# A change to a kernel

A Trainium2 kernel in raw Bass. Each change is traced through the code before it is run; then its result is given, and at the end why.

## The inputs

From the reference program:

~~~python
D_MODEL = 1024
BATCH = 1
SEQ = 512
DEPTH = 2
HEAD_DIM = 64
N_HEADS_A = 6
DILATED_PATTERNS = ((128, 1), (512, 4), (2048, 16))
N_HEADS_B = 6
Q_LORA_RANK = 384
KV_LORA_RANK = 256
QK_NOPE_DIM = 64
QK_ROPE_DIM = 32
V_HEAD_DIM = 64
ROPE_BASE = 10000.0
MLA_Q_BLOCK = 128
N_HEADS_C = 4
GRID_W = 64
NA_ROWS = 8
NA_COLS = 16
NA_COL_BLOCK = 16
NA_COL_SPAN = 32
WIDTH_A = N_HEADS_A * HEAD_DIM
WIDTH_B = N_HEADS_B * V_HEAD_DIM
WIDTH_C = N_HEADS_C * HEAD_DIM
MIX_WIDTH = WIDTH_A + WIDTH_B + WIDTH_C
SPLIT_SIZES = (WIDTH_A, WIDTH_A, WIDTH_A, Q_LORA_RANK, KV_LORA_RANK, QK_ROPE_DIM, WIDTH_C, WIDTH_C, WIDTH_C)
IN_COLS = sum(SPLIT_SIZES)
D_FF = 2816
N_EXPERTS = 8
TOP_K = 2
D_FF_EXPERT = 3584
MOE_BLOCK = 128
RMS_EPS = 1e-6
NEG_INF = -1e30
kernel_name = "hybrid_dilated_mla_neighbourhood_moe_encoder"
_drawn_inputs = setup_inputs
def setup_inputs(seed: int = 0) -> dict:
    key = jax.random.key(seed)
    ks = jax.random.split(key, 24)
    f32 = jnp.float32
    n_dense = (DEPTH + 1) // 2
    n_moe = DEPTH // 2
    res = (2 * DEPTH) ** -0.5
    def normal(k, shape, fan_in, gain=1.0):
        return jax.random.normal(k, shape, f32) * (gain * fan_in ** -0.5)
    def norm_gain(k, shape):
        return 1.0 + 0.02 * jax.random.normal(k, shape, f32)
    return {
        "x": jax.random.normal(ks[0], (BATCH, SEQ, D_MODEL), f32),
        "g_mix": norm_gain(ks[1], (DEPTH, D_MODEL)),
        "w_in": normal(ks[2], (DEPTH, D_MODEL, IN_COLS), D_MODEL),
        "g_q": norm_gain(ks[3], (DEPTH, Q_LORA_RANK)),
        "g_kv": norm_gain(ks[4], (DEPTH, KV_LORA_RANK)),
        "w_uq": normal(ks[5], (DEPTH, Q_LORA_RANK, N_HEADS_B * (QK_NOPE_DIM + QK_ROPE_DIM)), Q_LORA_RANK),
        "w_ukv": normal(ks[6], (DEPTH, KV_LORA_RANK, N_HEADS_B * (QK_NOPE_DIM + V_HEAD_DIM)), KV_LORA_RANK),
        "rpb": 0.1 * jax.random.normal(ks[7], (DEPTH, N_HEADS_C, 2 * NA_ROWS - 1, 2 * NA_COLS - 1), f32),
        "g_out_a": norm_gain(ks[8], (DEPTH, WIDTH_A)),
        "g_out_b": norm_gain(ks[9], (DEPTH, WIDTH_B)),
        "g_out_c": norm_gain(ks[10], (DEPTH, WIDTH_C)),
        "w_o": normal(ks[11], (DEPTH, MIX_WIDTH, D_MODEL), MIX_WIDTH, res),
        "g_ffn": norm_gain(ks[12], (DEPTH, D_MODEL)),
        "w1": normal(ks[13], (n_dense, D_MODEL, D_FF), D_MODEL),
        "w3": normal(ks[14], (n_dense, D_MODEL, D_FF), D_MODEL),
        "w2": normal(ks[15], (n_dense, D_FF, D_MODEL), D_FF, res),
        "w_router": normal(ks[16], (n_moe, D_MODEL, N_EXPERTS), D_MODEL),
        "e_w1": normal(ks[17], (n_moe, N_EXPERTS, D_MODEL, D_FF_EXPERT), D_MODEL),
        "e_w3": normal(ks[18], (n_moe, N_EXPERTS, D_MODEL, D_FF_EXPERT), D_MODEL),
        "e_w2": normal(ks[19], (n_moe, N_EXPERTS, D_FF_EXPERT, D_MODEL), D_FF_EXPERT, res),
        "g_final": norm_gain(ks[20], (D_MODEL,)),
    }
def setup_inputs(seed=0):
    import zlib
    import numpy as np
    out = dict(_drawn_inputs(seed))
    spreads = {}
    factors = {'g_q': 5.59,
     'g_kv': 3.313,
     'g_out_a': 4.992,
     'g_out_b': 4.04,
     'g_out_c': 5.026,
     'g_ffn': 3.173,
     'g_final': 2.965}
    for name, (base, spread) in spreads.items():
        noise = np.random.default_rng([zlib.crc32(name.encode()), seed]).standard_normal(out[name].shape)
        drawn = base * np.exp(spread * noise) if base else spread * noise
        out[name] = __import__('jax').numpy.asarray(drawn.astype(out[name].dtype))
    for name, factor in factors.items():
        out[name] = (out[name] * factor).astype(out[name].dtype)
    return out
~~~

## The kernel

This version passes the check below. Parts that the changes do not touch are left out, as marked.

~~~python
from contextlib import ExitStack
import concourse.bass as bass
from concourse import mybir
F32 = mybir.dt.float32
F32R = mybir.dt.float32r
U32 = mybir.dt.uint32
I32 = mybir.dt.int32
ALU = mybir.AluOpType
ACT = mybir.ActivationFunctionType
AX = mybir.AxisListType
P = 128
SEQ, D, LAYERS = 512, 1024, 2
NT = SEQ // P
ND = D // P
HD = 64
HA, HB, HC = 6, 6, 4
NH = HA + HB + HC
RQ, RKV, ROPE = 384, 256, 32
QKB = HD + ROPE
WA, WB, WC = HA * HD, HB * HD, HC * HD
IN_COLS = 3 * WA + RQ + RKV + ROPE + 3 * WC
COL_QA, COL_KA, COL_VA = 0, WA, 2 * WA
COL_B = 3 * WA
COL_QC = COL_B + RQ + RKV + ROPE
COL_KC, COL_VC = COL_QC + WC, COL_QC + 2 * WC
DB = RQ + RKV + ROPE
DFF = 2816
NE, DFE = 8, 3584
GRID, NAR, NAC = 64, 8, 16
EPS = 1e-6
NEG = -1e30
STRIP = 2 * SEQ - P
UNIT = 2 * P
NU = (2 * SEQ) // UNIT + NE - 1
PADW = 128
RING = 6144
T_ID = 0
T_EPS = T_ID + P
T_COS = T_EPS + 1
T_SIN = T_COS + NT * HB * 16
T_DIST = T_SIN + NT * HB * 16
T_AMASK = T_DIST + STRIP
T_CMASK = T_AMASK + STRIP
T_TRI = T_CMASK + GRID
T_ONES = T_TRI + P
T_UNIT = T_ONES + P
T_E = T_UNIT + NU * NE
T_W = T_E + NE
PAIRS = [("A", 0), ("A", 1), ("A", 2), ("B", 0), ("B", 1), ("B", 2), ("C", 0), ("C", 1)]
STEPS = NH * NT
FT = DFF // P
FE = DFE // P
ARENA = 25472
ROWS = 2 * D
FC = 4
CHUNKS = FE // FC
SLOTS = 7
SLOT = ND * FC * P
PARTS = 3 * CHUNKS
EHS = 4
GIVEN_GU, GIVEN_FREE, GIVEN_Y, GIVEN_TURN = FE, 4, 4, 2
Y_TURNS = {2: (0, 1), 4: (2, 3)}
CLASSES = [128, 132, 136, 140, 144, 148, 152, 156, 160, 168, 176, 184, 192, 208, 224, 256]
HIGH = -(1 << 12)
WS = 3
VS = 3
GROUPS = [(0, WA), (WA, WA + WB), (WA + WB, D)]
CH = DFF // UNIT
SLOPES = [2.0 ** (-8.0 * (h + 1) / HA) for h in range(HA)]
QSCALE = {"A": HD ** -0.5, "B": QKB ** -0.5, "C": HD ** -0.5}
ROT = 6
def front_jobs():
    j = []
    for t in range(NT + 1):
        j += [(("hT", t, i), "AD"[i]) for i in range(2)] if t < NT else []
        j += [(("cb", t - 1, i), "AD"[i]) for i in range(2)] if t else []
    j += [(("v", t, i), "AD"[i]) for t in range(NT) for i in range(2)]
    j += [(("cT", t, i), "AD"[i]) for t in range(NT) for i in range(2)]
    j += [(("qn", t, i), "A") for t in range(NT) for i in range(2)]
    j += [(("kvn", t, i), "D") for t in range(NT) for i in range(2)]
    j += prep_jobs(0)
    j += [(("S", 0), "D"), (("S", 1), "D")]
    for g in range(STEPS):
        if g + 2 < STEPS:
            j.append((("S", g + 2), "X" if PAIRS[(g + 2) // 8][0] == "B" else "D"))
        j.append((("PT", g), "AD"[g % 2]))
        p, k = g // 8, g % 8
        if p + 1 < len(PAIRS):
            j += prep_at(p + 1, k)
    for t in range(NT + 1):
        j += [(("yT", t, i), "AD"[i]) for i in range(2)] if t < NT else []
        j += [(("op", t - 1, 0), "D")] if t else []
    return j
def second_norm_jobs(l):
    j = []
    for t in range(NT + 2):
        j += [(("op", t, 1), "D")] if t < NT else []
        j += [(("h2", t - 1, i), "AD"[i]) for i in range(2)] if 1 <= t <= NT else []
        j += [(("lg", t - 2), "D")] if t >= 2 and l == LAYERS - 1 else []
    return j
def prep_jobs(p):
    if PAIRS[p][0] == "B":
        return [(("qk", p, w, i), "Q") for i in range(2) for w in range(2)]
    return [(("qk", p, w), "Q") for w in (1, 0)]
def prep_at(p, k):
    js = prep_jobs(p)
    at = [1, 2, 3, 4] if len(js) == 4 else [1, 3]
    return [js[at.index(k)]] if k in at else []
HIGH_AT = {1: [(1, 0)], 2: [(1, 1)], 3: [(0, 0), (0, 1)]}
LOW_AT = {1: [(1, 0)], 2: [(1, 1)], 3: [(0, 0)], 4: [(0, 1)]}
def parts_at(p, k, table):
    if PAIRS[p][0] == "B":
        return [name[2:] for name, _ in prep_at(p, k)]
    return table.get(k, [])
def dense_jobs():
    j = [((m, f), "AD"[m == "u"]) for f in range(FT) for m in ("g", "u")]
    j += [(("d", i, t), "D") for i in range(2) for t in range(NT)]
    return j
def moe_front_jobs():
    return [(("lt",), "D"), (("rk",), "D")]
def split_order():
    order = [("w", 0), ("w", 1), ("x", 0), ("w", 2), ("x", 1), ("x", 2), ("x", 3)]
    order += [("w", j) for j in range(WS, 2 * FT)] + [("h", 0), ("v", 0), ("v", 1)]
    for f in range(1, FT):
        order += [("h", f), ("v", f + 1)]
    return order + [("v", n) for n in range(FT + 1, 2 * FT)]
SPLITS = split_order()
def split_of(kind, j):
    return SPLITS.index((kind, j))
# ... lines 130 to 143 left out
    def bank(self, *name):
        return self.at[name] % ROT
    def filled(self, *name):
        return self.at[name] + 1
    def emptied(self, *name):
        return self.nth[self.at[name]]
def trunk(nc, a):
    J = Jobs()
    ctx = ExitStack()
    with ctx:
        def sb(name, cols, dt=F32, rows=P):
            return ctx.enter_context(nc.sbuf_tensor(name, [rows, cols], dt))
        def sem(name):
            return ctx.enter_context(nc.semaphore(name))
        ps = ctx.enter_context(nc.psum_tensor("ps", [P, 8, 512], F32))
        x = sb("x_rows", NT * D)
        hT_at = nc.sbuf_base
        hT = sb("hT", ND * SEQ)
# ... lines 162 to 167 left out
        A0 = sb("attention_arena", ARENA)
        off = [0]
        def part(n):
            s = off[0]
            off[0] += n
            assert off[0] <= ARENA, off[0]
            return A0[:, s:s + n]
# ... lines 175 to 182 left out
        x3 = x[:, :].rearrange("p (t d) -> p t d", t=NT)
# ... lines 184 to 209 left out
        ident = tab[:, T_ID:T_ID + P]
# ... lines 211 to 241 left out
        yrow = A0[:, ROWS:2 * ROWS].rearrange("p (b d) -> p b d", b=2)
# ... lines 243 to 245 left out
        eh = A0[:, at:at + EHS * UNIT].rearrange("p (f s) -> p f s", f=EHS)
        at += EHS * UNIT
        esil = A0[:, at:at + 2 * UNIT].rearrange("p (b s) -> p b s", b=2)
        at += 2 * UNIT
        logitT = A0[0:NE, at:at + SEQ]
        assert at + SEQ <= ARENA and EHS == NT
        h4 = on
        hot = A0[:, at - 2 * UNIT - EHS * UNIT:at - 2 * UNIT].rearrange("p (t s) -> p t s", t=NT)
        XT = hT[:, 0:ND * UNIT].rearrange("p (k s) -> p k s", k=ND)
        back = A0[:, 0:8 * D].rearrange("p (n d) -> p n d", n=2 * NT)
        used = [0]
        def rt(*shape):
            n = 1
            for d in shape:
                n *= d
            v = gains[:, 2 * D + used[0]:2 * D + used[0] + n]
            used[0] += n
            return v.rearrange("p (a b) -> p a b", a=shape[0]) if len(shape) == 2 else v
        logit, top, lot0, lot1, both = (rt(NT, NE) for _ in range(5))
        pick = rt(NT * NE).bitcast(U32).rearrange("p (t e) -> p t e", t=NT)
        rank, hit = rt(NT, NE), rt(NT, NE)
        pickf, slotf = rt(NT, 2), rt(NT, 2)
        gap, eg, den, g0, g1 = (rt(NT) for _ in range(5))
        tile_cnt = rt(NT, NE)
        cnt, more, units, incl, excl, first, tot = (rt(NE) for _ in range(7))
        past, owns, left = rt(NU, NE), rt(NU, NE), rt(NU, NE)
        planf = rt(3 * NU + 2)
        hot_at = rt(NT)
        plan = rt(3 * NU + 2).bitcast(I32)
        slot = rt(NT * 2).bitcast(U32)
        wr = rt(ND * NE).rearrange("p (k e) -> p k e", k=ND)
        rows_dram = nc.dram_tensor("rows_by_slot", [(NU + 2) * UNIT, D], F32).ap()
        y_dram = nc.dram_tensor("results_by_slot", [(NU + 1) * UNIT, D], F32).ap()
        pad_dram = nc.dram_tensor("padded_bias", [GRID, LAYERS * HC * 15, PADW], F32).ap()
        loaded = [sem("ring_loaded_0"), sem("ring_loaded_1")]
        tab_in, gains_in = sem("tables_loaded"), sem("gains_loaded")
        x_in = [sem(f"x_loaded_{t}") for t in range(NT)]
        ident_in, mix_in = sem("identity_loaded"), sem("first_gain_loaded")
# ... lines 284 to 302 left out
        fin_ready, sums_ready = sem("final_rows_ready"), sem("final_sums_ready")
        filled_before, router_in = sem("rows_filled_before_scatter"), sem("router_loaded")
        gates_sub, gates_exp, lots_ready = sem("gate_gap_ready"), sem("gate_exp_done"), sem("lots_ready")
        slots_ready, plan_ready, scattered = sem("slots_ready"), sem("plan_ready"), sem("rows_scattered")
        rows_in, slot_in = sem("unit_rows_loaded"), [sem(f"slot_loaded_{i}") for i in range(SLOTS)]
        turned, turn_out = sem("unit_turns_filled"), sem("unit_turns_emptied")
        gu_filled, e_silu, gu_free = sem("gate_up_filled"), sem("expert_silu_done"), sem("gate_up_banks_given")
        dn_done, y_out, y_stored = sem("down_steps_done"), sem("unit_results_emptied"), sem("results_stored")
        w2_used = sem("slices_of_w2_used")
        gathered = [sem(f"results_gathered_{t}") for t in range(NT)]
        hot_ready = sem("places_in_first_unit_ready")
        final_gain, idle_set = sem("final_gain_loaded"), sem("idle_rows_set")
        entries = []
        def wsrc(ap, c0, n):
            return ap[:, c0:c0 + n].rearrange("(k p) c -> p k c", p=P)
        def entry(key, loads, last):
            entries.append((key, loads, last))
        for l in range(LAYERS):
            w_in, w_uq, w_ukv, w_o = (a[n][l] for n in ("w_in", "w_uq", "w_ukv", "w_o"))
            entry((l, "b"), [(0, 8, DB, wsrc(w_in, COL_B, DB))], (l, "cb", NT - 1, 1))
# ... lines 323 to 347 left out
        def wview(key, i=0):
            n = n_of[key]
            o, k, c, _ = entries[n][1][i]
            s = (n % 2) * RING + o
            return ring[:, s:s + k * c].rearrange("p (k c) -> p k c", k=k)
        def layer_gains(l):
            return [(g_mix, a["g_mix"][l]), (g_ffn, a["g_ffn"][l]),
                    (g_out[:, 0:WA], a["g_out_a"][l]), (g_out[:, WA:WA + WB], a["g_out_b"][l]),
                    (g_out[:, WA + WB:], a["g_out_c"][l]), (g_q, a["g_q"][l]), (g_kv, a["g_kv"][l])]
        NG = 7
        block = ctx.enter_context(nc.Block())
        def parts_free(engine, kind, j):
            if kind == "w" and j >= WS:
                engine.wait_ge(filled, J.filled(0, "gu"[(j - WS) % 2], (j - WS) // 2))
            elif kind == "v" and j < VS:
                engine.wait_ge(filled, J.filled(0, "u", FT - 2 if j < 2 else FT - 1))
            elif kind == "v" and j - VS == FT - 1:
                engine.wait_ge(filled, J.filled(0, "d", 0, NT - 1))
            elif kind == "v":
                engine.wait_ge(w2_used, j - VS + 1 - (j - VS >= FT))
        @block.sync
        def _(sp):
            sp.dma_start(x3[:, 0, :], a["x"][0, 0:P, :]).then_inc(x_in[0], 16)
            sp.dma_start(tab[:, 0:T_COS], a["tables"][:, 0:T_COS]).then_inc(ident_in, 16)
            sp.dma_start(g_mix, a["g_mix"][0].partition_broadcast(P)).then_inc(mix_in, 16)
            sp.dma_start(x3[:, 1, :], a["x"][0, P:2 * P, :]).then_inc(x_in[1], 16)
            for n, (key, loads, last) in enumerate(entries):
                if n >= 2:
                    last_use = entries[n - 2][2]
                    if last_use[0] == "split":
                        sp.wait_ge(low_made, split_of(*last_use[1:]) + 1)
                    else:
                        sp.wait_ge(filled, J.filled(*last_use))
                for (o, k, c, src) in loads:
                    s = (n % 2) * RING + o
                    sp.dma_start(ring[:, s:s + k * c].rearrange("p (k c) -> p k c", k=k), src)\
                        .then_inc(loaded[n % 2], 16)
                if n == 0:
                    for t in range(2, NT):
                        sp.dma_start(x3[:, t, :], a["x"][0, t * P:(t + 1) * P, :]).then_inc(x_in[t], 16)
                    sp.dma_start(tab[:, T_COS:], a["tables"][:, T_COS:]).then_inc(tab_in, 16)
            L = LAYERS - 1
            def load_part(e, p):
                c, m = divmod(p, 3)
                if m < 2:
                    src = a[("e_w1", "e_w3")[m]][0][e][:, c * FC * P:(c + 1) * FC * P].rearrange("(k p) c -> p k c", p=P)
                    sp.dma_start(gate_up[p % SLOTS], src).then_inc(slot_in[p % SLOTS], 16)
                else:
                    src = a["e_w2"][0][e][c * FC * P:(c + 1) * FC * P, :].rearrange("(f p) c -> p f c", p=P)
                    sp.dma_start(down[p % SLOTS], src).then_inc(slot_in[p % SLOTS], 16)
            def slot_used(u, p):
                c, m = divmod(p, 3)
                sp.wait_ge(dn_done if m == 2 else gu_filled, u * FE + (c * FC + FC + GIVEN_GU))
            sp.wait_ge(pv_done, LAYERS * STEPS)
            for p in range(SLOTS - 3):
                load_part(0, p)
            assert n_of[(L, "o", 0)] % 2 == 1
            sp.wait_ge(filled, J.filled(L, "op", NT - 1, 0))
            load_part(0, SLOTS - 3)
            sp.wait_ge(filled, J.filled(L, "op", NT - 1, 1))
            load_part(0, SLOTS - 2)
            load_part(0, SLOTS - 1)
            sp.wait_ge(plan_ready, 1)
            n_units = sp.value_load(plan[0:1, 2 * NU:2 * NU + 1], min_val=1, max_val=NU)
            with sp.Fori(0, NU) as u:
                with sp.If(u < n_units):
                    e = sp.value_load(plan[0:1, bass.ds(u, 1)], min_val=0, max_val=NE - 1)
                    nxt = sp.value_load(plan[0:1, bass.ds(u + 2 * NU + 1, 1)], min_val=0, max_val=NE - 1)
                    for p in range(SLOTS, PARTS):
                        slot_used(u, p - SLOTS)
                        load_part(e, p)
                    with sp.If(u + 1 < n_units):
                        for p in range(SLOTS):
                            slot_used(u, PARTS - SLOTS + p)
                            load_part(nxt, p)
                    sp.sem_inc(idle_set, 16)
                with sp.Else():
                    sp.dma_start(y_dram[bass.ds(u * UNIT + UNIT, UNIT), :], a["x"][0][0:UNIT, :]).then_inc(idle_set, 16)
            for t in range(NT):
                sp.wait_ge(fin_ready, t + 1)
                sp.dma_start(a["out"][0][t * P:(t + 1) * P, :], x3[:, t, :]).then_inc(out_done, 16)
            sp.wait_ge(out_done, 16 * NT)
        @block.gpsimd
        def _(pool):
# ... lines 432 to 444 left out
            for l in range(LAYERS):
                for n in range(HA + HC):
# ... lines 447 to 461 left out
                    else:
# ... lines 463 to 471 left out
                        cm = tab[:, T_CMASK:T_CMASK + GRID].unsqueeze(1).to_broadcast([P, 14, GRID])
                        nc.gpsimd.tensor_tensor(b3, b3, cm, ALU.add).then_inc(strip_ready, 1)
                if l == 0:
                    for i in range((NU + 1) * UNIT // SEQ):
# ... lines 476 to 485 left out
            for t in range(NT):
                for j in range(2):
                    pool.indirect_dma_start(rows_dram, bass.IndirectOffsetOnAxis(ap=slot[:, 2 * t + j:2 * t + j + 1], axis=0),
                                            h4[:, t, :], None).then_inc(scattered, 16)
            pool.wait_ge(plan_ready, 1)
            n_units = pool.value_load(plan[0:1, 2 * NU:2 * NU + 1], min_val=1, max_val=NU)
            pool.wait_ge(scattered, 16 * 2 * NT)
            with pool.Fori(0, NU) as u:
                with pool.If(u < n_units):
                    pool.wait_ge(turned, u * 8 + 4)
                    pool.dma_start(rows, rows_dram[bass.ds(u * UNIT + 2 * UNIT, UNIT), :]
                                   .rearrange("(b p) d -> p b d", p=P)).then_inc(rows_in, 16)
            pool.wait_ge(y_stored, n_units * 16 + 32)
            pool.sem_inc(idle_set, 16)
            pool.wait_ge(idle_set, NU * 16 + 16)
            for t in range(NT):
                for j in range(2):
                    pool.indirect_dma_start(back[:, 2 * t + j, :], None, y_dram,
                                            bass.IndirectOffsetOnAxis(ap=slot[:, 2 * t + j:2 * t + j + 1], axis=0))\
                        .then_inc(gathered[t], 16)
            for t in range(NT):
                pool.wait_ge(gathered[t], 32)
        @block.tensor
        def _(pe):
            pe.wait_ge(ident_in, 16)
            def take(*name):
                n = J.at[name]
                if n >= ROT:
                    pe.wait_ge(emptied[J.who[n - ROT]], J.nth[n - ROT])
                return ps[:, n % ROT, :]
            def arrived(key):
                n = n_of[key]
                pe.wait_ge(loaded[n % 2], full_at[n])
            def emptied_upto(*name):
                pe.wait_ge(emptied[J.who[J.at[name]]], J.emptied(*name))
            def turn(job, srcs):
                b = take(*job)
                for i, s in enumerate(srcs):
                    w = s.shape[1]
                    last = nc.tensor.transpose(b[0:w, i * P:(i + 1) * P], s, ident)
                last.then_inc(filled, 1)
            def rows_times(job, lhsT, w, kt, t, c0, n):
                b = take(*job)
                for k in range(kt):
                    last = nc.tensor.matmul(b[:, 0:n], lhsT[:, k, t * P:(t + 1) * P], w[:, k, c0:c0 + n],
                                            start=(k == 0), stop=(k == kt - 1))
                last.then_inc(filled, 1)
            def cols_times(job, w, c0, ks):
                b = take(*job) if 0 in ks else ps[:, J.bank(*job), :]
                for k in ks:
                    last = nc.tensor.matmul(b[:, :], w[:, k, c0:c0 + P], hT3[:, k, :],
                                            start=(k == 0), stop=(k == ND - 1))
                if ND - 1 in ks:
                    last.then_inc(filled, 1)
            def parts_made(n):
                pe.wait_ge(low_made, n + 1)
                pe.wait_ge(high_made, n + 1)
            def norm_turn(l, name, t):
                rows = h4 if name == "h2" else mixed
                pe.wait_ge(h_ready, (2 * l + (name == "h2")) * NT + t + 1)
                for i in range(2):
                    turn((l, name, t, i), [rows[:, t, (4 * i + k) * P:(4 * i + k + 1) * P] for k in range(4)])
            def turned_rows_stored(l, name, t):
                emptied_upto(l, name, t, 0)
                emptied_upto(l, name, t, 1)
            def prep(l, name, ks=range(ND)):
                p, w = name[1], name[2]
                kind, pp = PAIRS[p]
                if kind == "B":
                    h = 2 * pp + name[3]
                    src = kvn4 if w else qn4
                    turn((l,) + name, [src[:, t, h, 0:QKB] for t in range(NT)])
                    return
                key = (l, "qk" + kind)
                arrived(key)
                cols_times((l,) + name, wview(key), (WA if kind == "A" else WC) * w + P * pp, ks)
            def logits(t):
                turned_rows_stored(LAYERS - 1, "h2", t)
                b = take(LAYERS - 1, "lg", t)
                for k in range(ND):
                    last = nc.tensor.matmul(b[0:NE, 0:P], wr[:, k, :], hT3[:, k, t * P:(t + 1) * P],
                                            start=(k == 0), stop=(k == ND - 1))
                last.then_inc(filled, 1)
# ... lines 569 to 684 left out
                        def product(f, t):
                            v = v_parts[(i * FT + f) % VS]
                            parts = ((hl3[f], 0), (hh3[:, f, :], 1), (hh3[:, f, :], 0))
                            for n, (h, j) in enumerate(parts):
                                last = nc.tensor.matmul(banks[t], h[:, t * P:(t + 1) * P], v[:, j, :],
                                                        start=(f == 0 and n == 0), stop=(f == FT - 1 and n == 2))
                            return last
# ... lines 692 to 719 left out
            nc.tensor.matmul(b[:, 0:NT * NE], tri, every, start=True, stop=True)
            nc.tensor.matmul(b[:, P:P + NT * NE], ones, every, start=True, stop=True).then_inc(filled, 1)
            pe.wait_ge(emptied["D"], J.emptied(l, "rk"))
            for i in range(4):
                pe.wait_ge(turn_out, i - 1 + GIVEN_TURN)
                for k in range(2):
                    for t in range(NT):
# ... lines 727 to 734 left out
            def rows_turned(i):
                for k in range(2):
                    for r in range(2):
                        last = nc.tensor.transpose(ps[:, 6 + i % 2, (2 * k + r) * P:(2 * k + r + 1) * P],
                                                   rows[:, r, (2 * i + k) * P:(2 * i + k + 1) * P], ident)
                last.then_inc(turned, 1)
            def next_rows_turned(u, i):
                pe.wait_ge(rows_in, u * 16 + 16)
                pe.wait_ge(turn_out, u * 8 + (4 + i + 3 + GIVEN_TURN))
                rows_turned(i)
            def results_turned(u, i):
                pe.wait_ge(y_out, u * 4 + GIVEN_Y)
                pe.wait_ge(turn_out, u * 8 + (i + 3 + GIVEN_TURN))
                for r in range(2):
                    for k in range(2):
                        last = nc.tensor.transpose(ps[:, 6 + i % 2, (2 * r + k) * P:(2 * r + k + 1) * P],
                                                   yT[:, 2 * i + k, r * P:(r + 1) * P], ident)
                last.then_inc(turned, 1)
            def part_in(u, p):
                pe.wait_ge(slot_in[p % SLOTS], (u * (PARTS // SLOTS) + (p // SLOTS + 1)) * 16)
            def gate_up_step(u, f, n):
                c, i = divmod(f, FC)
                pe.wait_ge(gu_free, u * FE + (f - 1 + GIVEN_FREE))
                for m in range(2):
                    if i == 0:
                        part_in(u, 3 * c + m)
                    w = gate_up[(3 * c + m) % SLOTS]
                    for k in range(ND):
                        last = nc.tensor.matmul(ps[:, f % 2, m * UNIT:m * UNIT + n], w[:, k, i * P:(i + 1) * P],
                                                XT[:, k, 0:n], start=(k == 0), stop=(k == ND - 1))
                last.then_inc(gu_filled, 1)
            def down_step(u, f, n):
                c, i = divmod(f, FC)
                if i == 0:
                    part_in(u, 3 * c + 2)
                if f == 0:
                    pe.wait_ge(y_out, u * 4 + GIVEN_Y)
                pe.wait_ge(gu_free, u * FE + (f + 1 + GIVEN_FREE))
                w = down[(3 * c + 2) % SLOTS]
                for d in range(ND):
                    at = (d % 2) * UNIT
                    last = nc.tensor.matmul(ps[:, 2 + d // 2, at:at + n], w[:, i, d * P:(d + 1) * P], eh[:, f % EHS, 0:n],
                                            start=(f == 0 and d % 2 == 0), stop=(f == FE - 1), skip_group_check=True)
                last.then_inc(dn_done, 1)
            def unit_body(u, n):
                pe.wait_ge(turn_out, u * 8 + (4 + GIVEN_TURN))
                for f in range(FE):
                    if f == FE - 1:
# ... lines 783 to 797 left out
            def body_of(n):
                return f"unit_of_up_to_{n}"
# ... lines 800 to 813 left out
                    more = f"over_{i + 1}" if i + 2 < len(CLASSES) else body_of(CLASSES[-1])
                    pe.br_lt(held, n + 1, on_true=body_of(n), on_false=more)
            for n in reversed(CLASSES):
                with nc.body(body_of(n), valid_engines=only_pe):
                    u = pe.snap(at_unit, min_val=0, max_val=NU - 1)
                    back = unit_body(u, n)
                    pe.addr_align(256, offset=255, max_nops=0)
                    pe.br("unit_next").branch_hint(back)
            nc.switch_bb("units_done")
            for i in range(4):
                results_turned(n_units, i)
        @block.scalar
        def _(act):
            def bank(*name):
                act.wait_ge(filled, J.filled(*name))
                return ps[:, J.bank(*name), :]
            def copy_out(dst, job, n=512):
                nc.scalar.copy(dst, bank(*job)[:, 0:n]).then_inc(emptied["A"], 1)
            roots = [0, 0]
            def root(n):
                roots[0] += 1
                act.wait_ge(sq_done, roots[0])
                nc.scalar.activation(rms[:, 0:n], ssq[:, 0:n], ACT.Sqrt).then_inc(rms_ready, 1)
            links = [0]
            def square(src, col, scratch=hr[:, 1, :]):
                n = src.shape[1]
                if links[0]:
                    act.wait_ge(act_link, links[0])
                links[0] += 1
                nc.scalar.activation(scratch[:, 0:n], src, ACT.Square, scale=n ** -0.5,
                                     accum_out=ssq[:, col:col + 1]).then_inc(act_link, 1)
            def own_root(c0, c1):
                roots[1] += 1
                act.wait_ge(act_link, links[0])
                nc.scalar.activation(rms[:, c0:c1], ssq[:, c0:c1], ACT.Sqrt, bias=eps).then_inc(rms_ready, 1)
            def x_root(t, *scratch):
                square(x3[:, t, :], t, *scratch)
                own_root(t, t + 1)
            def group(l, i):
                c0, c1 = GROUPS[i]
                act.wait_ge(o_out, l * NH + c1 // HD)
                for t in range(NT):
                    square(on[:, t, c0:c1], 3 * t + i)
            act.wait_ge(ident_in, 16)
            def split(job):
                l, name, t, i = job
                return hT3[:, 4 * i:4 * i + 4, t * P:(t + 1) * P]
# ... lines 861 to 873 left out
            def prep_high(l, p, ks):
                for k in ks:
                    for w, i in parts_at(p, k, HIGH_AT):
                        high_of_head(l, p, w, i)
            def first_norm_turned(l, t):
                if t < NT:
                    copy_out(split((l, "hT", t, 0)), (l, "hT", t, 0))
                if t:
                    copy_out(cn[:, t - 1, 0:RQ], (l, "cb", t - 1, 0), RQ)
            def second_norm_turned(l, t):
                copy_out(split((l, "h2", t, 0)), (l, "h2", t, 0))
                if l == 0:
                    high_part("x", t)
            def high_part(kind, j):
# ... lines 888 to 897 left out
                src = high[:, n % 2] if kind in "xw" else high[:, n % 2].rearrange("p k c -> p (k c)")[:, 0:SEQ]
                nc.scalar.copy(dst, src).then_inc(high_made, 1)
            def expo(l, g):
                h, t = divmod(g, NT)
                act.wait_ge(nmax_ready, l * STEPS + g + 1)
                if l * STEPS + g >= 3:
                    ll, gg = divmod(l * STEPS + g - 3, STEPS)
                    act.wait_ge(filled, J.filled(ll, "PT", gg))
                if t == 0 and l * NH + h >= 2:
                    act.wait_ge(o_out, l * NH + h - 1)
                src = ps[:, J.bank(l, "S", g), :] if PAIRS[h // 2][0] == "B" else sc[:, g % 2, :]
                nc.scalar.activation(pr[:, g % 3, :], src, ACT.Exp, bias=nmx[:, g % 4:g % 4 + 1],
                                     accum_out=ls[:, h % 2, t:t + 1]).then_inc(emptied["X"], 1)
            for l in range(LAYERS):
# ... lines 912 to 934 left out
                for g in range(STEPS):
                    if g % 2 == 0:
                        b = bank(l, "PT", g)
                        if l * STEPS + g >= 2:
                            act.wait_ge(pv_done, l * STEPS + g - 1)
                        nc.scalar.copy(pt[:, 0, :], b).then_inc(emptied["A"], 1)
                    if g + 2 < STEPS:
                        expo(l, g + 2)
# ... lines 943 to 971 left out
            act.wait_ge(gates_sub, 1)
            nc.scalar.activation(eg, gap, ACT.Exp).then_inc(gates_exp, 1)
            act.wait_ge(plan_ready, 1)
            act.sem_inc(turn_out, GIVEN_TURN)
            act.sem_inc(y_stored, 16)
            n_units = act.value_load(plan[0:1, 2 * NU:2 * NU + 1], min_val=1, max_val=NU)
            def rows_out(u, i, before):
                act.wait_ge(turned, u * 8 + (before + i + 1))
                nc.scalar.copy(XT[:, 2 * i:2 * i + 2, :], ps[:, 6 + i % 2, :]).then_inc(turn_out, 1)
            def results_out(u, i):
                act.wait_ge(turned, u * 8 + (4 + i + 1))
                if i == 0:
                    act.wait_ge(y_stored, u * 16 + 16)
                nc.scalar.copy(yrow[:, :, 2 * P * i:2 * P * (i + 1)],
                               ps[:, 6 + i % 2, :].rearrange("p (r c) -> p r c", r=2)).then_inc(turn_out, 1)
                if i == 3:
                    act.wait_ge(turn_out, u * 8 + (8 + GIVEN_TURN))
                    act.dma_start(y_dram[bass.ds(u * UNIT, UNIT), :].rearrange("(b p) d -> p b d", p=P), yrow)\
                        .then_inc(y_stored, 16)
            for i in range(4):
                rows_out(0, i, 0)
            act.wait_ge(scattered, 16 * 2 * NT)
            with act.Fori(0, NU) as u:
                with act.If(u < n_units):
                    for f in range(FE):
                        act.wait_ge(gu_filled, u * FE + (f + 1 + GIVEN_GU))
                        act.wait_ge(gu_free, u * FE + (f - 1 + GIVEN_FREE))
                        nc.scalar.activation(esil[:, f % 2, :], ps[:, f % 2, 0:UNIT], ACT.Silu).then_inc(e_silu, 1)
                        for i in Y_TURNS.get(f, ()):
                            results_out(u, i)
                    for i in range(4):
                        rows_out(u, i, 8)
            for i in range(4):
                results_out(n_units, i)
            for t in range(NT):
                act.wait_ge(sums_ready, t + 1)
                x_root(t)
        @block.vector
        def _(dve):
            links = [0]
            def link(ins):
                links[0] += 1
                ins.then_inc(dve_link, 1)
                dve.wait_ge(dve_link, links[0])
            def bank(*name):
                dve.wait_ge(filled, J.filled(*name))
                return ps[:, J.bank(*name), :]
            def copy_out(dst, job, n=512):
                nc.vector.tensor_copy(dst, bank(*job)[:, 0:n]).then_inc(emptied["D"], 1)
            def square(src, scratch, col, width):
                link(nc.vector.tensor_tensor_reduce(scratch, src, src, 1.0 / width, 0.0, ALU.mult, ALU.add,
                                                    ssq[:, col:col + 1]))
            roots = [0]
            def roots_in(c0, c1):
                roots[0] += 1
                dve.wait_ge(rms_ready, roots[0])
                link(nc.vector.reciprocal(rr[:, c0:c1], rms[:, c0:c1]))
            def inverse(n):
                nc.vector.tensor_scalar(ssq[:, 0:n], ssq[:, 0:n], EPS, None, ALU.add).then_inc(sq_done, 1)
                roots_in(0, n)
            def norm_rows(l, name, gain, ready, between):
                out = h4 if name == "h2" else mixed
                def normed(t):
                    roots_in(t, t + 1)
                    nc.vector.scalar_tensor_tensor(out=out[:, t, :], in0=x3[:, t, :], scalar=rr[:, t:t + 1],
                                                   in1=gain, op0=ALU.mult, op1=ALU.mult).then_inc(h_ready, 1)
                if name == "h2":
                    for t in range(NT + 2):
# ... lines 1040 to 1085 left out
            def prep_low(l, p, ks):
                for k in ks:
                    for w, i in parts_at(p, k, LOW_AT):
                        low_of_head(l, p, w, i)
# ... lines 1090 to 1110 left out
            def head_out(l, h):
                p, i = divmod(h, 2)
                kind, pp = PAIRS[p]
                dve.wait_ge(emptied["X"], l * STEPS + NT * h + NT)
                link(nc.vector.reciprocal(rl[:, h % 2, :], ls[:, h % 2, :]))
                dve.wait_ge(pv_done, l * STEPS + NT * h + NT)
                c = ROPE if kind == "B" else HD * i
                o = ps[:, ROT + h % 2, :].rearrange("p (t c) -> p t c", t=NT)[:, :, c:c + HD]
                r = rl[:, h % 2, :].unsqueeze(2).to_broadcast([P, NT, HD])
                nc.vector.tensor_tensor(on[:, :, h * HD:(h + 1) * HD], o, r, ALU.mult).then_inc(o_out, 1)
            def rotate(x1, x2, cos, sin, n):
                w = [sc_flat[:, i * 384:i * 384 + n * 16].rearrange("p (n c) -> p n c", c=16) for i in range(2)]
                w += [st_flat[:, i * 384:i * 384 + n * 16].rearrange("p (n c) -> p n c", c=16) for i in range(2)]
                for dst, s, f in ((w[0], x1, cos), (w[1], x2, sin), (w[2], x1, sin), (w[3], x2, cos)):
                    last = nc.vector.tensor_tensor(dst, s, f, ALU.mult)
                link(last)
                nc.vector.tensor_tensor(x1, w[0], w[1], ALU.subtract)
                return nc.vector.tensor_tensor(x2, w[2], w[3], ALU.add)
            sc_flat = soft[:, 5 * SEQ:7 * SEQ]
            st_flat = soft[:, 3 * SEQ:5 * SEQ]
            def add_to_x(l, job, t, i):
                xs = x3[:, t, 512 * i:512 * i + 512]
                nc.vector.tensor_tensor(xs, bank(l, *job), xs, ALU.add).then_inc(emptied["D"], 1)
# ... lines 1134 to 1166 left out
            def attention_added(t):
                add_to_x(l, ("op", t, 1), t, 1)
                if l == 0 and t < WS:
                    low_part("w", t)
            def second_norm_between(t):
                if 1 <= t <= NT:
                    copy_out(hT3[:, 4:8, (t - 1) * P:t * P], (l, "h2", t - 1, 1))
                    if l == 0:
                        low_part("x", t - 1)
                if t >= 2 and l == LAYERS - 1:
                    logits_out(t - 2)
            def logits_out(t):
                V.tensor_copy(logitT[:, t * P:(t + 1) * P], bank(LAYERS - 1, "lg", t)[0:NE, 0:P])\
                    .then_inc(emptied["D"], 1)
            tt, V = nc.vector.tensor_tensor, nc.vector
            for l in range(LAYERS):
                def latent(t):
                    copy_out(cn[:, t, RQ:DB], (l, "cb", t, 1), RKV + ROPE)
# ... lines 1185 to 1217 left out
                        nc.vector.tensor_copy(kv[:, :, QKB:160], b[:, :, 1, :]).then_inc(emptied["D"], 1)
# ... lines 1219 to 1236 left out
                        nc.vector.tensor_copy(pt[:, 1, :], b).then_inc(emptied["D"], 1)
# ... lines 1238 to 1282 left out
            link(last)
            tt(gap, top[:, :, 1], top[:, :, 0], ALU.subtract).then_inc(gates_sub, 1)
            link(V.tensor_copy(pickf, pick[:, :, 0:2]))
            eno = tab[:, T_E:T_E + NE].unsqueeze(1).to_broadcast([P, NT, NE])
            for j, lot in enumerate((lot0, lot1)):
                last = tt(lot, eno, pickf[:, :, j:j + 1].to_broadcast([P, NT, NE]), ALU.is_equal)
            link(last)
            tt(both, lot0, lot1, ALU.add).then_inc(lots_ready, 1)
            dve.wait_ge(gates_exp, 1)
            link(V.tensor_scalar(den, eg, 1.0, None, ALU.add))
# ... lines 1293 to 1296 left out
            V.tensor_copy(tile_cnt, b[:, P:P + NT * NE].rearrange("p (t e) -> p t e", t=NT)).then_inc(emptied["D"], 1)
# ... lines 1298 to 1315 left out
            for j, lot in enumerate((lot0, lot1)):
                link(tt(hit, lot, rank, ALU.mult))
                link(V.tensor_reduce(slotf[:, :, j], hit, AX.X, ALU.add))
            V.tensor_scalar(slot, slotf.rearrange("p t j -> p (t j)"), float(UNIT), None, ALU.add).then_inc(slots_ready, 1)
            unit = tab[:, T_UNIT:T_UNIT + NU * NE].rearrange("p (u e) -> p u e", u=NU)
            def over(v):
                return v.unsqueeze(1).to_broadcast([P, NU, NE])
# ... lines 1323 to 1332 left out
            link(V.tensor_scalar(planf[:, NU:2 * NU], planf[:, NU:2 * NU], float(UNIT), None, ALU.min))
            V.tensor_copy(planf[:, 2 * NU + 1:3 * NU], planf[:, 1:NU])
            V.memset(planf[:, 3 * NU:3 * NU + 2], 0.0)
            link(V.tensor_copy(planf[:, 2 * NU:2 * NU + 1], incl[:, NE - 1:NE]))
            V.tensor_copy(plan, planf).then_inc(plan_ready, 1)
            dve.wait_ge(plan_ready, 1)
            dve.wait_ge(emptied["D"], J.emptied(l, "rk"))
            V.memset(yT.rearrange("p k s -> p (k s)"), 0.0).then_inc(y_out, GIVEN_Y)
            dve.sem_inc(gu_free, GIVEN_FREE)
            n_units = dve.value_load(plan[0:1, 2 * NU:2 * NU + 1], min_val=1, max_val=NU)
            with dve.Fori(0, NU) as u:
                with dve.If(u < n_units):
                    for f in range(FE):
                        dve.wait_ge(e_silu, u * FE + (f + 1))
                        dve.wait_ge(dn_done, u * FE + (f - EHS + 1 + GIVEN_GU))
                        tt(eh[:, f % EHS, :], ps[:, f % 2, UNIT:2 * UNIT], esil[:, f % 2, :], ALU.mult).then_inc(gu_free, 1)
                    dve.wait_ge(dn_done, u * FE + (FE + GIVEN_GU))
                    dve.wait_ge(turned, u * 8 + 8)
                    for i in range(4):
                        V.tensor_copy(yT[:, 2 * i:2 * i + 2, :].rearrange("p k s -> p (k s)"), ps[:, 2 + i, :]).then_inc(y_out, 1)
            dve.wait_ge(final_gain, 16)
            for t in range(NT + 1):
                if t < NT:
                    dve.wait_ge(gathered[t], 32)
                    for j, gt in enumerate((g0, g1)):
                        last = V.scalar_tensor_tensor(out=x3[:, t, :], in0=back[:, 2 * t + j, :], scalar=gt[:, t:t + 1],
                                                      in1=x3[:, t, :], op0=ALU.mult, op1=ALU.add)
                        if j == 0:
                            link(last)
                    last.then_inc(sums_ready, 1)
                if t:
                    roots_in(t - 1, t)
                    V.scalar_tensor_tensor(out=x3[:, t - 1, :], in0=x3[:, t - 1, :], scalar=rr[:, t - 1:t],
                                           in1=g_mix, op0=ALU.mult, op1=ALU.mult).then_inc(fin_ready, 1)
def shape_tables():
    import numpy as np
    tab = np.zeros((P, T_W), np.float32)
    tab[:, T_ID:T_ID + P] = np.eye(P)
    tab[:, T_EPS] = EPS
# ... lines 1372 to 1389 left out
_INS = ["x", "g_mix", "w_in", "g_q", "g_kv", "w_uq", "w_ukv", "rpb", "g_out_a", "g_out_b", "g_out_c", "w_o",
        "g_ffn", "w1", "w3", "w2", "w_router", "e_w1", "e_w3", "e_w2", "g_final"]
def kernel(**inputs):
# ... lines 1393 to 1398 left out
    for name in _INS + ["tables"]:
        v = shape_tables() if name == "tables" else _np.ascontiguousarray(inputs[name])
        arrays[f"in_{name}_dram"] = v
        aps[name] = nc.dram_tensor(f"in_{name}_dram", v.shape, _mybir.dt.from_np(v.dtype), kind="ExternalInput").ap()
    aps["out"] = nc.dram_tensor("out_0_dram", (1, SEQ, D), F32, kind="ExternalOutput").ap()
# ... lines 1404 to 1407 left out
~~~

## The check

Each version is built for the chip and then run in the instruction-level simulator with its race detector on. The run must end, and the outputs must be finite and agree with the reference within bounds. A version can fail by a data race, a semaphore race, a deadlock, NaN or inf, wrong values, a read of memory that it has not written, or a refusal by the build. The simulator fills memory that was never written with NaN and refuses most reads of bytes that still belong to an earlier tile.

## Change 1, to the kernel above

~~~diff
--- before.py
+++ after.py
@@ -69,6 +69,7 @@
 SLOPES = [2.0 ** (-8.0 * (h + 1) / HA) for h in range(HA)]
 QSCALE = {"A": HD ** -0.5, "B": QKB ** -0.5, "C": HD ** -0.5}
 ROT = 6
+LAST_BANKS = [(2, 3, 4, 5), (0, 1, 2, 3)]
 def front_jobs():
     j = []
     for t in range(NT + 1):
@@ -252,7 +253,9 @@
         h4 = on
         hot = A0[:, at - 2 * UNIT - EHS * UNIT:at - 2 * UNIT].rearrange("p (t s) -> p t s", t=NT)
         XT = hT[:, 0:ND * UNIT].rearrange("p (k s) -> p k s", k=ND)
-        back = A0[:, 0:8 * D].rearrange("p (n d) -> p n d", n=2 * NT)
+        back = A0[:, 4 * D:12 * D].rearrange("p (n d) -> p n d", n=2 * NT)
+        gate_rows = hT[:, ND * UNIT:ND * UNIT + NT * UNIT].rearrange("p (t s) -> p t s", t=NT)
+        gate_cols = hT[:, ND * UNIT + NT * UNIT:].rearrange("p (r s) -> p r s", r=2)
         used = [0]
         def rt(*shape):
             n = 1
@@ -271,6 +274,9 @@
         past, owns, left = rt(NU, NE), rt(NU, NE), rt(NU, NE)
         planf = rt(3 * NU + 2)
         hot_at = rt(NT)
+        last_at, in_last, last_hit, last_gate, gate_part = rt(1), rt(NT, 2), rt(NT, 2), rt(NT), rt(NT)
+        early_f, last_place = rt(NT, 2), rt(NT)
+        early = rt(NT * 2).bitcast(U32)
         plan = rt(3 * NU + 2).bitcast(I32)
         slot = rt(NT * 2).bitcast(U32)
         wr = rt(ND * NE).rearrange("p (k e) -> p k e", k=ND)
@@ -310,6 +316,9 @@
         dn_done, y_out, y_stored = sem("down_steps_done"), sem("unit_results_emptied"), sem("results_stored")
         w2_used = sem("slices_of_w2_used")
         gathered = [sem(f"results_gathered_{t}") for t in range(NT)]
+        early_ready, gates_placed = sem("early_slots_ready"), sem("gates_of_last_unit_placed")
+        gates_turned, gates_out = sem("gates_of_last_unit_turned"), sem("gates_of_last_unit_emptied")
+        last_summed, last_added = sem("last_unit_sums_filled"), sem("last_unit_first_halves_added")
         hot_ready = sem("places_in_first_unit_ready")
         final_gain, idle_set = sem("final_gain_loaded"), sem("idle_rows_set")
         entries = []
@@ -409,6 +418,7 @@
             load_part(0, SLOTS - 1)
             sp.wait_ge(plan_ready, 1)
             n_units = sp.value_load(plan[0:1, 2 * NU:2 * NU + 1], min_val=1, max_val=NU)
+            sp.dma_start(y_dram[bass.ds(n_units * UNIT, UNIT), :], a["x"][0][0:UNIT, :]).then_inc(idle_set, 16)
             with sp.Fori(0, NU) as u:
                 with sp.If(u < n_units):
                     e = sp.value_load(plan[0:1, bass.ds(u, 1)], min_val=0, max_val=NE - 1)
@@ -495,13 +505,16 @@
                     pool.wait_ge(turned, u * 8 + 4)
                     pool.dma_start(rows, rows_dram[bass.ds(u * UNIT + 2 * UNIT, UNIT), :]
                                    .rearrange("(b p) d -> p b d", p=P)).then_inc(rows_in, 16)
-            pool.wait_ge(y_stored, n_units * 16 + 32)
+            pool.wait_ge(early_ready, 1)
+            pool.wait_ge(y_stored, n_units * 16 + 16)
+            pool.wait_ge(dn_done, n_units * FE + (GIVEN_GU - 8))
+            pool.wait_ge(gu_filled, n_units * FE + (GIVEN_GU - 4))
             pool.sem_inc(idle_set, 16)
-            pool.wait_ge(idle_set, NU * 16 + 16)
+            pool.wait_ge(idle_set, NU * 16 + 32)
             for t in range(NT):
                 for j in range(2):
                     pool.indirect_dma_start(back[:, 2 * t + j, :], None, y_dram,
-                                            bass.IndirectOffsetOnAxis(ap=slot[:, 2 * t + j:2 * t + j + 1], axis=0))\
+                                            bass.IndirectOffsetOnAxis(ap=early[:, 2 * t + j:2 * t + j + 1], axis=0))\
                         .then_inc(gathered[t], 16)
             for t in range(NT):
                 pool.wait_ge(gathered[t], 32)
@@ -820,8 +833,23 @@
                     pe.addr_align(256, offset=255, max_nops=0)
                     pe.br("unit_next").branch_hint(back)
             nc.switch_bb("units_done")
+            pe.wait_ge(gates_placed, NT)
+            for r in range(2):
+                for t in range(NT):
+                    last = nc.tensor.transpose(ps[:, r, t * P:(t + 1) * P], gate_rows[:, t, r * P:(r + 1) * P], ident)
+                last.then_inc(gates_turned, 1)
             for i in range(4):
                 results_turned(n_units, i)
+            pe.wait_ge(gates_out, 2)
+            for half in range(2):
+                pe.wait_ge(turn_out, n_units * 8 + (2 * half + 2 + GIVEN_TURN))
+                for t in range(NT):
+                    if half and t >= 2:
+                        pe.wait_ge(last_added, t - 1)
+                    for r in range(2):
+                        last = nc.tensor.matmul(ps[:, LAST_BANKS[half][t], :], gate_cols[:, r, t * P:(t + 1) * P],
+                                                yrow[:, r, half * 512:(half + 1) * 512], start=(r == 0), stop=(r == 1))
+                    last.then_inc(last_summed, 1)
         @block.scalar
         def _(act):
             def bank(*name):
@@ -978,13 +1006,13 @@
             def rows_out(u, i, before):
                 act.wait_ge(turned, u * 8 + (before + i + 1))
                 nc.scalar.copy(XT[:, 2 * i:2 * i + 2, :], ps[:, 6 + i % 2, :]).then_inc(turn_out, 1)
-            def results_out(u, i):
+            def results_out(u, i, store=True):
                 act.wait_ge(turned, u * 8 + (4 + i + 1))
                 if i == 0:
                     act.wait_ge(y_stored, u * 16 + 16)
                 nc.scalar.copy(yrow[:, :, 2 * P * i:2 * P * (i + 1)],
                                ps[:, 6 + i % 2, :].rearrange("p (r c) -> p r c", r=2)).then_inc(turn_out, 1)
-                if i == 3:
+                if i == 3 and store:
                     act.wait_ge(turn_out, u * 8 + (8 + GIVEN_TURN))
                     act.dma_start(y_dram[bass.ds(u * UNIT, UNIT), :].rearrange("(b p) d -> p b d", p=P), yrow)\
                         .then_inc(y_stored, 16)
@@ -1001,8 +1029,11 @@
                             results_out(u, i)
                     for i in range(4):
                         rows_out(u, i, 8)
+            for r in range(2):
+                act.wait_ge(gates_turned, r + 1)
+                nc.scalar.copy(gate_cols[:, r, :], ps[:, r, :]).then_inc(gates_out, 1)
             for i in range(4):
-                results_out(n_units, i)
+                results_out(n_units, i, store=False)
             for t in range(NT):
                 act.wait_ge(sums_ready, t + 1)
                 x_root(t)
@@ -1339,6 +1370,21 @@
             dve.wait_ge(emptied["D"], J.emptied(l, "rk"))
             V.memset(yT.rearrange("p k s -> p (k s)"), 0.0).then_inc(y_out, GIVEN_Y)
             dve.sem_inc(gu_free, GIVEN_FREE)
+            link(V.tensor_scalar(last_at, incl[:, NE - 1:NE], float(UNIT), -float(UNIT), ALU.mult, ALU.add))
+            link(V.tensor_scalar(in_last, slotf, last_at[:, 0:1], None, ALU.is_ge))
+            link(V.tensor_scalar(early_f, in_last, -1.0, 1.0, ALU.mult, ALU.add))
+            link(V.scalar_tensor_tensor(out=early_f, in0=slotf, scalar=float(UNIT), in1=early_f,
+                                        op0=ALU.add, op1=ALU.mult))
+            V.tensor_copy(early, early_f.rearrange("p t j -> p (t j)")).then_inc(early_ready, 1)
+            link(V.tensor_scalar(last_hit, slotf, last_at[:, 0:1], place[:, 0:1], ALU.subtract, ALU.add))
+            link(tt(last_hit, last_hit, in_last, ALU.mult))
+            link(V.tensor_reduce(last_place, last_hit, AX.X, ALU.add))
+            link(tt(last_gate, in_last[:, :, 0], g0, ALU.mult))
+            link(tt(gate_part, in_last[:, :, 1], g1, ALU.mult))
+            link(tt(last_gate, last_gate, gate_part, ALU.add))
+            for t in range(NT):
+                V.tensor_scalar(gate_rows[:, t, :], place, last_place[:, t:t + 1], last_gate[:, t:t + 1],
+                                ALU.is_equal, ALU.mult).then_inc(gates_placed, 1)
             n_units = dve.value_load(plan[0:1, 2 * NU:2 * NU + 1], min_val=1, max_val=NU)
             with dve.Fori(0, NU) as u:
                 with dve.If(u < n_units):
@@ -1351,15 +1397,21 @@
                     for i in range(4):
                         V.tensor_copy(yT[:, 2 * i:2 * i + 2, :].rearrange("p k s -> p (k s)"), ps[:, 2 + i, :]).then_inc(y_out, 1)
             dve.wait_ge(final_gain, 16)
+            for t in range(NT):
+                dve.wait_ge(gathered[t], 32)
+                for j, gt in enumerate((g0, g1)):
+                    link(V.scalar_tensor_tensor(out=x3[:, t, :], in0=back[:, 2 * t + j, :], scalar=gt[:, t:t + 1],
+                                                in1=x3[:, t, :], op0=ALU.mult, op1=ALU.add))
+            def last_sum(half, t):
+                dve.wait_ge(last_summed, NT * half + t + 1)
+                part = x3[:, t, half * 512:(half + 1) * 512]
+                return tt(part, ps[:, LAST_BANKS[half][t], :], part, ALU.add)
+            for t in range(NT):
+                last_sum(0, t).then_inc(last_added, 1)
             for t in range(NT + 1):
                 if t < NT:
-                    dve.wait_ge(gathered[t], 32)
-                    for j, gt in enumerate((g0, g1)):
-                        last = V.scalar_tensor_tensor(out=x3[:, t, :], in0=back[:, 2 * t + j, :], scalar=gt[:, t:t + 1],
-                                                      in1=x3[:, t, :], op0=ALU.mult, op1=ALU.add)
-                        if j == 0:
-                            link(last)
-                    last.then_inc(sums_ready, 1)
+                    dve.wait_ge(last_added, NT)
+                    last_sum(1, t).then_inc(sums_ready, 1)
                 if t:
                     roots_in(t - 1, t)
                     V.scalar_tensor_tensor(out=x3[:, t - 1, :], in0=x3[:, t - 1, :], scalar=rr[:, t - 1:t],
~~~

### Trace

1. Diff, in order.
- `LAST_BANKS`: banks 2..5, then banks 0..3.
- `back` moves to A0 columns 4096..12288. `gate_rows` is hT 2048..3072 and `gate_cols` is hT 3072..4096.
- Eight small `rt` views, which shift `plan`, `slot` and `wr`.
- Six semaphores.
- SP: one filler DMA into `y_dram` at row n_units*256, with an increment on `idle_set`.
- Pool: new waits (`early_ready`, `y_stored`, `dn_done`, `gu_filled`, `idle_set`); the gather is indexed by `early`.
- PE: gate transposes into banks 0 and 1, then 16 final matmuls from `gate_cols` and `yrow`.
- ACT: gate copies, and the last `results_out` without its store.
- DVE: early slots, gates, gathered sums, then `last_sum`.

2. Space of the `rt` views. New words: 1+8+8+4+4+8+4+8 = 45. The older ones sum to 790, so 835 words are used. The gains after 2*D hold part of 3*D+640 words if the seven gains fill the buffer, and its declaration is left out. `wr` moves only from 726 to 771. No failure shows here.

3. Filler and `idle_set`. NU = 1024/256+7 = 11. SP adds 16 for the filler and 16 on each of 11 trips, and Pool adds 16: 208. The wait is `NU * 16 + 32` = 208. With n_units = 11 the filler covers rows 2816..3071, inside 12*256 = 3072. Stores cover u*256 for u below n_units and the Else branch starts at (n_units+1)*256, so all are disjoint. This closes.

4. Does the gather see its rows? `slot` is `slotf` + 256, so unit v sits at row (v+1)*256. ACT's `results_out(u)` stores unit u-1 there, and `results_out(0)` stores the zeros of the memset at row 0. `early` gives row 0 to pairs in the last unit. `y_stored` totals 16 + 16*n_units, matching `n_units * 16 + 16`. The integer indices are published by `early_ready`, which Pool waits on. This closes.

5. Does `back` overwrite live weights? The slot addresses are on lines left out. If slots 0 and 1 lie at 4096..12288, their last parts are p=14 (c=4, m=2, f 16..19) and p=15 (c=5, m=0, f 20..23). The waits for the last unit reach 20 down steps and 24 gate steps: (n-1)*28+28+20 = n*28+20, which is `n_units * FE + (GIVEN_GU - 8)`, and likewise with -4. They match exactly; the placement itself rests on the unseen lines.

6. Gate values on DVE. `last_at` = (n_units-1)*256; one unit serves one expert, so at most one of a token's two choices is in it. A token with none has gate 0, so its row is zero. Each step passes through `link`, which waits for completion; the Trainium skill's page on VectorE states that program order alone does not make a same-engine read safe, so these waits matter. `place` is defined on lines left out; the expression subtracts its base column consistently. The copy into `early` is followed by independent work. hT columns 2048..4096 were read by the logits matmuls, whose completion DVE waited on in `logits_out`. No fault is found.

7. Gate transposes in banks 0 and 1. The last readers are ACT's Silu and DVE's product for f=26 and f=27. PE's `down_step` for f=27 waits `gu_free` at u*28+28+4, which follows both readers. ACT copies bank r after `gates_turned` r+1, and PE waits `gates_out` 2 before reading `gate_cols`. While ACT reads bank 0, PE writes bank 1, a different bank. This closes.

8. Banks of the final matmuls. Half 0 uses 2..5: `results_turned` has waited `y_out` at n*4+4, so DVE's copies are over. Half 1 uses 0 and 1 after `gates_out`; for t=2, `last_added` 1 frees bank 2, and for t=3, 2 frees bank 3. The `start`/`stop` pair is per bank. This closes.

9. Is `yrow` written before the matmuls read it? Producer:
`nc.scalar.copy(yrow[:, :, 2 * P * i:2 * P * (i + 1)], ...).then_inc(turn_out, 1)`.
Copies 0 and 1 write columns 0..511, copies 2 and 3 write 512..1023. Count of `turn_out`: 2 by `sem_inc`, 4 by `rows_out(0, i, 0)`, 8 per unit. After n units it stands at 8n+6 before any last result. With n=5 that is 46; copies 0..3 take it to 47, 48, 49, 50. ACT's own wait before a store agrees: `u * 8 + (8 + GIVEN_TURN)`, 50 at u=5.

10. Consumer: `pe.wait_ge(turn_out, n_units * 8 + (2 * half + 2 + GIVEN_TURN))`. Half 0 waits for 44 and half 1 for 46. The needs are 48 and 50. Both thresholds are already reached before the first last-unit copy.

11. Does another wait cover half 0? `results_turned(n_units, 3)` waits `u * 8 + (i + 3 + GIVEN_TURN)` = 40+8 = 48, so copies 0 and 1 have completed when PE goes on. Half 0 is safe.

12. Does another wait cover half 1? It reads `yrow[:, r, 512:1024]`, needing 50. PE's strongest earlier value is 48. `gates_out` was raised before the result copies. At t=0 and t=1 no `last_added` wait runs, and `last_added` comes from DVE, whose half-0 sums depend on PE's half-0 matmuls and gathers, never on copies 2 and 3. Pool's waits do not include them either. Nothing orders ACT's writes of columns 512..1023 before PE's reads. The engines run separate streams, as the Trainium skill's overview says, and synchronize only by semaphores.

13. Final sums. Half-0 adds follow linked gather sums; half-1 adds wait `last_added` at NT, touch other columns, and publish `sums_ready` before ACT's square. No hang appears: PE gets gates from before DVE's loop, ACT then gets banks 0 and 1, and then banks 6 and 7.

14. Weighing. The missing order in step 12 exists on every schedule, whether or not the bytes happen to land in time: eight matmuls of half 0 may hide it in values, but the detector looks for an ordering chain and there is none. Stale finite `yrow` values would be a later consequence. The unseen placement of slots and `place` is a lesser doubt. The forecast is a data race on `yrow` between ACT's copies 2 and 3 and PE's second-half matmuls.

Verdict before the run: it fails with a data race (chance of passing: 5 in 100).

### Result

The version failed with a data race.

~~~text
RaceCondition: Single-core race (core 0)
READ(attention_arena) without proper synchronization with prior op WRITE(attention_arena) which is Activation instruction #842, but this READ is only synchronized with Activation instructions through #841.
Prior Instruction I-22050 : ACT TensorCopy wait:S[unit_turns_filled]>=R[Activation_tmp_22047] out=[dt.float32@attention_arena_set+2560:[[25472, 128], [1024, 2], [1, 256]]] in=[dt.float32@ps_set+3072:[[4096, 128], [1, 512]]]  update:S[unit_turns_emptied]++1
Current Instruction I-20318 :  PE Matmult wait:S[unit_turns_emptied]>=R[PE_tmp_20282] out=[dt.float32@ps_set:[[4096, 128], [1, 512]]] in=[dt.float32@attention_arena_set+2560:[[25472, 128], [1, 512]], dt.float32@hT_set+3072:[[4096, 128], [1, 128]]] start_tensor_calc=True stop_tensor_calc=False tile_size=(128, 128) tile_position=(0, 0) 
~~~

## Trying a fix

Step 12 found this. The prior write, Activation #842 at column 2560, is copy 2 into `yrow`. The PE read at 2560, with `gate_cols` at 3072 and bank 0, is half 1, t=0, ordered only through #841. The threshold must become 8n+8 and 8n+10.

~~~diff
--- before.py
+++ after.py
@@ -843,5 +843,5 @@
             pe.wait_ge(gates_out, 2)
             for half in range(2):
-                pe.wait_ge(turn_out, n_units * 8 + (2 * half + 2 + GIVEN_TURN))
+                pe.wait_ge(turn_out, n_units * 8 + (2 * half + 6 + GIVEN_TURN))
                 for t in range(NT):
                     if half and t >= 2:
~~~

The waits become 8n+8 after copies 0 and 1 and 8n+10 after all four. ACT reaches 8n+10 needing only turns that PE issues earlier, so no cycle appears, and no space changes. The remaining doubts are faults that the race hid: the unseen slot addresses under `back`, the unseen definition of `place`, and zero gates multiplying stale result rows, which looks harmless while those rows are finite. Chance of passing: 87 in 100.

The patched version passed the check.

The pass confirms that ordering the second half after all four copies ends the race; the patched version was not run on a chip. It cures the fault. Half 0 gains no order, since `results_turned(n_units, 3)` already waits for 8n+8; half 1 gives up only an overlap that was never safe. The forecast's "needing only turns" is false: `results_out` also has `act.wait_ge(y_stored, u * 16 + 16)`, met here by the store that ACT issues in the last unit's trip of the loop.

## Why change 1 failed

The rule is in the Trainium skill's overview page: engines run in parallel and order only through semaphores, so a read needs some chain of waits that includes the last write that it reads. Half 1 had none: its own wait, 8n+6, counts none of the four last copies, and PE's earlier wait, 8n+8, counts only copies 0 and 1. Before the change PE did not read `yrow`; ACT's wait for 8n+10 ordered the copies before the store.

On a chip. It would be exposed too, since PE could read old or half-written `yrow`; no chip run shows it (not run).

The trace in hindsight. Steps 9, 10 and 12 decided it, and their numbers hold on recounting. Step 6 has false words: "Each step passes through `link`". The copy into `early` increments `early_ready`, and the four `gate_rows` writes increment `gates_placed`, without `link`. Step 6 also says that the expression subtracts the base column of `place`; the code subtracts `last_at` and adds `place[:, 0:1]`. Neither affected the forecast. The patched version's pass leaves no sign of the doubts in steps 5 and 6 about slot placement and `place`, for the simulator only; both rest on left-out lines.

To carry over. When a new engine reads a buffer that another engine fills piece by piece, recount the shared semaphore from its initial gift and earlier loops, and check that the threshold is at least the value after the last piece read, unless another wait already orders that piece before the read, as for half 0.
